# A change to a kernel

A Trainium2 kernel in Tile for eight cores. Each change is traced through the code before it is run; then its result is given, and at the end why.

## The inputs

From the reference program:

~~~python
D_MODEL = 1024
BATCH = 1
SEQ = 1024
DEPTH = 2
N_MIXERS = 2
N_META = 16
N_HEADS = 8
HEAD_DIM = D_MODEL // (2 * N_HEADS)
V_DIM = 2 * HEAD_DIM
CONV_WIDTH = 3
CONV_GROUPS = 8
D_FF = 4 * D_MODEL
Q_BLOCK = 128
RMS_EPS = 1e-6
N_ATTN_LAYERS = (DEPTH + 1) // 2
N_CONV_LAYERS = DEPTH // 2
kernel_name = 'hybrid_diffattn_shortconv_sqrelu_trunk'
_drawn_inputs = setup_float32
def setup_float32(seed: int = 0) -> dict:
    key = jax.random.key(0)
    ks = jax.random.split(key, 10)
    x = jax.random.normal(ks[0], (BATCH, SEQ, D_MODEL), jnp.float32)
    meta_tokens = jax.random.normal(ks[1], (N_META, D_MODEL), jnp.float32)
    norm_g = 1.0 + 0.05 * jax.random.normal(ks[2], (DEPTH, 4, D_MODEL), jnp.float32)
    w_in = jax.random.normal(ks[3], (DEPTH, D_MODEL, 3 * D_MODEL), jnp.float32) * D_MODEL ** -0.5
    w_out = jax.random.normal(ks[4], (DEPTH, D_MODEL, D_MODEL), jnp.float32) * D_MODEL ** -0.5
    lambda_params = 0.1 * jax.random.normal(ks[5], (N_ATTN_LAYERS, 4, HEAD_DIM), jnp.float32)
    subln_g = 1.0 + 0.05 * jax.random.normal(ks[6], (N_ATTN_LAYERS, V_DIM), jnp.float32)
    conv_w = jax.random.normal(ks[7], (N_CONV_LAYERS, CONV_WIDTH, D_MODEL), jnp.float32) * CONV_WIDTH ** -0.5
    w_up = jax.random.normal(ks[8], (DEPTH, D_MODEL, D_FF), jnp.float32) * D_MODEL ** -0.5
    w_down = jax.random.normal(ks[9], (DEPTH, D_FF, D_MODEL), jnp.float32) * D_FF ** -0.5
    return {'x': x, 'meta_tokens': meta_tokens, 'norm_g': norm_g, 'w_in': w_in, 'w_out': w_out,
            'lambda_params': lambda_params, 'subln_g': subln_g, 'conv_w': conv_w,
            'w_up': w_up, 'w_down': w_down}
def setup_float32(seed=0):
    import zlib
    import numpy as np
    out = dict(_drawn_inputs(seed))
    spreads = {}
    factors = {}
    for name, (base, spread) in spreads.items():
        noise = np.random.default_rng([zlib.crc32(name.encode()), seed]).standard_normal(out[name].shape)
        drawn = base * np.exp(spread * noise) if base else spread * noise
        out[name] = __import__('jax').numpy.asarray(drawn.astype(out[name].dtype))
    for name, factor in factors.items():
        out[name] = (out[name] * factor).astype(out[name].dtype)
    return out
def setup_inputs():
    return {k: jnp.asarray(v).astype(jnp.bfloat16) for k, v in setup_float32(0).items()}
~~~

## The kernel

This version passes the check below.

~~~python
import ml_dtypes
import numpy as np
import concourse.bass as bass
from concourse import mybir
from concourse.libnrt import CoreAddress, get_dma_mask_from_physical, logical_to_physical_core_id
F32 = mybir.dt.float32
BF = mybir.dt.bfloat16
ALU = mybir.AluOpType
ACTF = mybir.ActivationFunctionType
AX = mybir.AxisListType.X
GROUPS = [list(range(8))]
L = 1040
D = 1024
NB = 128
EPS = 1e-6
LAM0 = 0.8 - 0.6
T = 130
NBUF = 14
NPRE = 12
def sdma(a, b):
    return get_dma_mask_from_physical(logical_to_physical_core_id(a, 0), logical_to_physical_core_id(b, 0))
def input_shard_spec():
    return {}
def _consts():
    bf = ml_dtypes.bfloat16
    i = np.arange(128)
    ident = np.eye(128, dtype=np.float32)
    mq = np.where(i[None, :] > i[:, None], -1e30, 0.0)
    mt = mq.T
    ones = np.full((128, 128), 1.0 / D)
    m0 = np.where(i[:, None] >= 16, -1e30, 0.0) * np.ones((1, 128))
    cst = np.stack([ident, mq, mt, ones, m0], axis=1).astype(bf)
    pos = np.arange(L)
    hi, lo = (pos // 8) * 8, pos % 8
    kb = np.zeros((8, 33, L), np.float32)
    qb = np.zeros((8, 33, L), np.float32)
    for h in range(8):
        s = 2.0 ** -(h + 1)
        kb[h, 0], kb[h, 1], kb[h, 2], kb[h, 3], kb[h, 32] = s * hi, s * lo, 1, 1, 1
        qb[h, 0], qb[h, 1], qb[h, 2], qb[h, 3] = 1, 1, -s * hi, -s * lo
    sel = np.zeros((8, 16, 2), np.float32)
    for r in range(8):
        sel[r, 2 * r, 0] = sel[r, 2 * r + 1, 1] = 1
    return cst, kb.astype(bf), qb.astype(bf), sel.astype(bf)
def kernel(tc, ins, outs):
    nc = tc.nc
    V, A, G, PE, SP = nc.vector, nc.scalar, nc.gpsimd, nc.tensor, nc.sync
    x = ins["x"][0]
    meta, norm_g, w_in, w_out = ins["meta_tokens"], ins["norm_g"], ins["w_in"], ins["w_out"]
    w_up, w_down = ins["w_up"], ins["w_down"]
    out = outs[0][0]
    cst_np, kb_np, qb_np, sel_np = _consts()
    cst_d = nc.inline_tensor(cst_np, name="cst")
    kb_d = nc.inline_tensor(kb_np, name="kbias")
    qb_d = nc.inline_tensor(qb_np, name="qbias")
    sel_d = nc.inline_tensor(sel_np, name="selh")
    def mm(o, lhsT, rhs, start, stop):
        return PE.matmul(o, lhsT, rhs, start=start, stop=stop, skip_group_check=True)
    A.preload_act_table_set("natural_log_exp_and_others")
    def rsqrt(o, i, scale=1.0, bias=0.0):
        A.activation(o, i, ACTF.Ln, bias=bias, scale=scale)
        A.activation(o, o, ACTF.Exp, scale=-0.5)
    pers = tc.sbuf_pool(name="pers", bufs=1)
    wpool = tc.sbuf_pool(name="wpool", bufs=NBUF)
    with pers as sb, wpool as wp:
        specs = []
        def add(src):
            specs.append(src)
            return len(specs) - 1
        c_out0 = [add(w_out[0, kh * 512:(kh + 1) * 512, :].rearrange("(k p) d -> p k d", p=128)) for kh in range(2)]
        c_mlp = [[], []]
        def add_mlp(l):
            for c in range(8):
                u = add(w_up[l, :, c * 512:(c + 1) * 512].rearrange("(k p) f -> p k f", p=128))
                d = add(w_down[l, c * 512:(c + 1) * 512, :].rearrange("(k p) d -> p k d", p=128))
                c_mlp[l].append((u, d))
        add_mlp(0)
        c_in1 = []
        for half in range(2):
            c_in1.append([add(w_in[1, :, j * 1024 + half * 512: j * 1024 + half * 512 + 512].rearrange("(k p) f -> p k f", p=128)) for j in range(3)])
        c_out1 = [add(w_out[1, kh * 512:(kh + 1) * 512, :].rearrange("(k p) d -> p k d", p=128)) for kh in range(2)]
        add_mlp(1)
        wtiles = {}
        def load(i, after=None):
            if i >= len(specs) or i in wtiles:
                return
            src = specs[i]
            t = wp.tile([128, src.shape[1], src.shape[2]], BF, name="wchunk")
            d = SP.dma_start(out=t[:], in_=src)
            if after is not None:
                tc.add_manual_dep(d.ins, after.ins.name, mybir.DependencyInfo(mybir.DependencyClass.Sync, mybir.DependencyReason.DATA), reason="behind the exchange")
            wtiles[i] = t
        def done(i):
            load(i + NBUF)
        xm = sb.tile([16, D], BF, name="xm")
        cst = sb.tile([128, 5, 128], BF, name="cst_sb")
        A.dma_start(out=cst[:], in_=cst_d[:])
        A.dma_start(out=xm[:], in_=meta[:, :])
        ident, mq, mt, ones, m0 = (cst[:, i, :] for i in range(5))
        gv = sb.tile([128, 128], BF, name="gv")
        A.dma_start(out=gv[0:64, :], in_=norm_g.rearrange("l n (k p) -> (l n k) p", p=128))
        A.dma_start(out=gv[64:88, :], in_=ins["conv_w"].rearrange("l w (k p) -> (l w k) p", p=128))
        A.dma_start(out=gv[88:89, :], in_=ins["subln_g"][:, :])
        lamv = sb.tile([128, 4, 64], BF, name="lamv")
        A.dma_start(out=lamv[:], in_=ins["lambda_params"].rearrange("l a b -> l (a b)").to_broadcast([128, 256]).rearrange("p (a b) -> p a b", a=4))
        gfin = sb.tile([128, 1024], BF, name="gfin")
        gT = sb.tile([128, 89], F32, name="gT")
        hres = sb.tile([128, 8, T], F32, name="hres")
        osrc = sb.tile([128, 8, T], BF, name="osrc")
        odst = sb.tile([128, 8, T], BF, name="odst")
        nlam = sb.tile([128, 1], F32, name="nlam")
        epst = sb.tile([128, 1], F32, name="epst")
        V.memset(epst[:], EPS)
        wz = sb.tile([128, 128], BF, name="wz")
        V.memset(wz[:], 0.0)
        def gcol(l, n, k):
            i = (l * 4 + n) * 8 + k
            return gT[:, i:i + 1]
        def gblk(l, n, k0, k1, t):
            i = (l * 4 + n) * 8
            return gT[:, i + k0:i + k1].unsqueeze(2).to_broadcast([128, k1 - k0, t])
        with tc.sbuf_pool(name="pre", bufs=1) as pre, tc.sbuf_pool(name="pre2", bufs=3) as pre2, \
                tc.psum_pool(name="psS", bufs=2) as psS, tc.psum_pool(name="psT", bufs=2) as psT, \
                tc.psum_pool(name="psA", bufs=2) as psA, tc.psum_pool(name="psO", bufs=2) as psO:
            xbt = []
            xb = []
            for q in range(4):
                t = pre.tile([128, 2, D], BF, name=f"xb{q}")
                xbt.append(t)
                xb += [t[:, 0, :], t[:, 1, :]]
            for c in range(2):
                SP.dma_start(out=xbt[0][:, c, :], in_=x[128 * c:128 * c + 128, :])
            SP.dma_start(out=xbt[1][:], in_=x[256:512, :].rearrange("(b p) d -> p b d", p=128))
            pid = SP.partition_id()
            wqkv = pre.tile([128, 8, 3, 128], BF, name="wqkv")
            for j in range(3):
                SP.dma_start(out=wqkv[:, :, j, :], in_=w_in[0, :, bass.ds(pid * 128 + j * 1024, 128)].rearrange("(k p) c -> p k c", p=128))
            for q in range(2, 4):
                SP.dma_start(out=xbt[q][:], in_=x[256 * q:256 * q + 256, :].rearrange("(b p) d -> p b d", p=128))
            qa = pre.tile([128, 2, L], BF, name="qa")
            ka = pre.tile([128, 2, L], BF, name="ka")
            G.memset(qa[96:128, :, :], 0.0)
            G.memset(ka[96:128, :, :], 0.0)
            for c in range(2):
                SP.dma_start(out=qa[64:97, c, :], in_=qb_d[bass.ds(pid, 1), :, :].rearrange("o r l -> (o r) l"))
                SP.dma_start(out=ka[64:97, c, :], in_=kb_d[bass.ds(pid, 1), :, :].rearrange("o r l -> (o r) l"))
            xo = pre.tile([128, D], BF, name="xo")
            xh = pre.tile([16, D], BF, name="xh")
            sel = pre.tile([16, 2], BF, name="sel")
            for i in range(NPRE):
                load(i)
                if i == 2:
                    SP.dma_start(out=sel[:], in_=sel_d[bass.ds(pid, 1), :, :].rearrange("o r l -> (o r) l"))
                    SP.dma_start(out=xo[:], in_=x[bass.ds(pid * 128, 128), :])
                    SP.dma_start(out=xh[0:2, :], in_=meta[14:16, :])
                    for r in range(1, 8):
                        SP.dma_start(out=xh[2 * r:2 * r + 2, :], in_=x[128 * r - 2:128 * r, :])
                    SP.dma_start(out=gfin[:], in_=norm_g[1, 3:4, :].to_broadcast([128, 1024]))
            hT = pre.tile([128, 8, 8, 128], BF, name="hT")
            hm = pre.tile([128, 8, 16], BF, name="hm")
            v1 = pre.tile([128, 8, 130], BF, name="v1")
            G.memset(v1[:, :, 128:129], 1.0)
            vm = pre.tile([128, 130], BF, name="vm")
            G.memset(vm[:], 0.0)
            G.memset(vm[0:16, 128:129], 1.0)
            ss = pre.tile([128, 9], F32, name="ss")
            rsd = pre.tile([128, 9], F32, name="rsd")
            rbc = pre.tile([128, L], F32, name="rbc")
            rsb = pre.tile([128, 2, 9], BF, name="rsb")
            junk = pre.tile([128, D], BF, name="junk")
            def sumsq(xx, n, i):
                A.activation(junk[0:n, :], xx, ACTF.Square, accum_out=ss[0:n, i:i + 1])
            def xT(xx, n, dst):
                tp = psT.tile([128, 8, 128], BF, name="st")
                for k in range(8):
                    PE.transpose(tp[:, k, 0:n], xx[:, k * 128:(k + 1) * 128], ident[0:n, 0:n])
                V.tensor_copy(dst, tp[:, :, 0:n])
            def rstds(i0, i1):
                rsqrt(rsd[:, i0:i1], ss[:, i0:i1], scale=1.0 / D, bias=epst[:])
                V.tensor_copy(rsb[:, 0, i0:i1], rsd[:, i0:i1])
                V.tensor_tensor(rsb[:, 1, i0:i1], rsd[:, i0:i1], rsb[:, 0, i0:i1], ALU.subtract)
            def rbcast(i0, i1, n, c0):
                p = psA.tile([128, 512], F32, name="t1")
                for i in range(i0, i1):
                    for e in range(2):
                        mm(p[:, (i - i0) * 128:(i - i0) * 128 + n], rsb[0:n, e, i:i + 1].to_broadcast([n, 128]), ident[0:n, 0:n], e == 0, e == 1)
                m = (i1 - i0 - 1) * 128 + n
                A.activation(rbc[:, c0:c0 + m], p[:, 0:m], ACTF.Copy)
            def qkev(p, n, c0, dst, scale):
                for c in range(2):
                    pr = slice(64 * c, 64 * c + 64)
                    if scale == 1.0:
                        V.tensor_tensor(dst[0:64, c, c0:c0 + n], p[pr, 0:n], rbc[pr, c0:c0 + n], ALU.mult)
                    else:
                        V.scalar_tensor_tensor(dst[0:64, c, c0:c0 + n], p[pr, 0:n], scale, rbc[pr, c0:c0 + n], ALU.mult, ALU.mult)
            def qkmm(hf, j):
                p = psS.tile([128, 512], F32, name="s")
                for k in range(8):
                    mm(p[:], wqkv[:, k, j, :], hT[:, 4 * hf:4 * hf + 4, k, :], k == 0, k == 7)
                return p
            def qkproj(hf):
                for j, dst, scale in ((0, qa, 0.125), (1, ka, 1.0)):
                    qkev(qkmm(hf, j), 512, 16 + 512 * hf, dst, scale)
            def qkmeta():
                for j, dst, scale in ((0, qa, 0.125), (1, ka, 1.0)):
                    p = psA.tile([128, 16], F32, name="t1")
                    for k in range(8):
                        mm(p[:], wqkv[:, k, j, :], hm[:, k, :], k == 0, k == 7)
                    qkev(p, 16, 0, dst, scale)
            def vp1(b):
                for _ in vproj([b]):
                    pass
            def vproj(bs):
                for b in bs:
                    vp = psA.tile([128, 128], F32, name="t1")
                    if b < 0:
                        for k in range(8):
                            mm(vp[0:16, :], hm[:, k, :], wqkv[:, k, 2, :], k == 0, k == 7)
                        A.activation(vm[0:16, 0:128], vp[0:16, :], ACTF.Copy, scale=rsd[0:16, 4:5])
                        continue
                    for k in range(8):
                        mm(vp[:], hT[:, b, k, :], wqkv[:, k, 2, :], k == 0, k == 7)
                    i = b if b < 4 else b + 1
                    A.activation(v1[:, b, 0:128], vp[:], ACTF.Copy, scale=rsd[:, i:i + 1])
                    yield
            V.memset(ss[:], 1.0)
            jm = pre.tile([16, D], BF, name="jm")
            def warm(n):
                p = psO.tile([128, 128], F32, name="av")
                for _ in range(n):
                    mm(p[:], wz[:], wz[:], True, True)
            with tc.manual_schedule():
                warm(22)
                for i in range(4):
                    sumsq(xb[i], 128, i)
                    xT(xb[i], 128, hT[:, i])
                    if i == 1:
                        warm(8)
                        pt = psA.tile([128, 128], BF, name="t1")
                        PE.transpose(pt[:, 0:89], gv[0:89, :], ident[0:89, 0:89])
                        V.tensor_copy(gT[:], pt[:, 0:89])
                for k in range(8):
                    V.tensor_scalar(wqkv[:, k, 0, :], wqkv[:, k, 0, :], gcol(0, 0, k), None, ALU.mult)
                G.tensor_tensor(wqkv[:, :, 2, :], wqkv[:, :, 2, :], gblk(0, 0, 0, 8, 128), ALU.mult)
                warm(14)
                xT(xm[:], 16, hm[:])
                rstds(0, 4)
                pq = qkmm(0, 0)
                rbcast(0, 4, 128, 16)
                for k in range(8):
                    V.tensor_scalar(wqkv[:, k, 1, :], wqkv[:, k, 1, :], gcol(0, 0, k), None, ALU.mult)
                V.scalar_tensor_tensor(jm[:], xm[:], 1.0, xm[:], ALU.mult, ALU.mult, accum_out=ss[0:16, 4:5])
                rstds(4, 5)
                sumsq(xb[4], 128, 5)
                pk = qkmm(0, 1)
                qkev(pq, 512, 16, qa, 0.125)
                xT(xb[4], 128, hT[:, 4])
                sumsq(xb[5], 128, 6)
                qkev(pk, 512, 16, ka, 1.0)
                xT(xb[5], 128, hT[:, 5])
                rbcast(4, 5, 16, 0)
                vp1(-1)
                vp1(0)
                qkmeta()
                sumsq(xb[6], 128, 7)
                xT(xb[6], 128, hT[:, 6])
                vp1(1)
                vp1(2)
                sumsq(xb[7], 128, 8)
                xT(xb[7], 128, hT[:, 7])
                vp1(3)
                rstds(5, 9)
                lt = pre.tile([128, 2, 64], F32, name="lt")
                ls = pre.tile([128, 2], F32, name="ls")
                V.tensor_tensor(lt[:], lamv[:, 0:4:2, :], lamv[:, 1:4:2, :], ALU.mult)
                V.reduce_sum(ls[:], lt[:], axis=AX)
                A.activation(ls[:], ls[:], ACTF.Exp)
                V.tensor_tensor(nlam[:], ls[:, 0:1], ls[:, 1:2], ALU.subtract)
                V.tensor_scalar(nlam[:], nlam[:], LAM0, None, ALU.add)
            def maxpass(b):
                n, q0 = (128, 16 + 128 * b) if b >= 0 else (16, 0)
                q1 = q0 + n
                m = -(-q1 // 256)
                ed = [q1 * i // m for i in range(m + 1)]
                nm = pre2.tile([128, 2], BF, name="nm")
                nmx = pre2.tile([128, 2, 5], F32, name="nmx")
                for i in range(m):
                    k0, k1 = ed[i], ed[i + 1]
                    s = psS.tile([128, 2, 256], F32, name="s")
                    for c in range(2):
                        mm(s[0:n, c, 0:k1 - k0], qa[:, c, q0:q1], ka[:, c, k0:k1], True, k1 != q1)
                        if k1 == q1:
                            mm(s[0:n, c, q0 - k0:k1 - k0], ident[:, 0:n], mq[:, 0:n], False, True)
                    if m == 1:
                        V.tensor_reduce(nm[0:n, :], s[0:n, :, 0:k1 - k0], AX, ALU.max, negate=True)
                    else:
                        V.tensor_reduce(nmx[0:n, :, i:i + 1], s[0:n, :, 0:k1 - k0], AX, ALU.max, negate=True)
                    yield
                if m > 1:
                    V.tensor_reduce(nm[0:n, :], nmx[0:n, :, 0:m], AX, ALU.min)
                r = psA.tile([128, 2, 128], F32, name="t1")
                for c in range(2):
                    mm(r[:, c, 0:n], nm[0:n, c:c + 1].to_broadcast([n, 128]), ident[0:n, 0:n], True, True)
                A.activation(qa[96:97, :, q0:q1], r[96:97, :, 0:n], ACTF.Copy)
            pt_of = {}
            def softmax(b):
                if b < 0:
                    p = pre2.tile([16, 2, 16], BF, name="pTm")
                    pt_of[b] = p
                    st = psT.tile([16, 2, 16], F32, name="st")
                    for c in range(2):
                        mm(st[:, c, :], ka[:, c, 0:16], qa[:, c, 0:16], True, False)
                        mm(st[:, c, :], ident[0:16, 0:16], mt[0:16, 0:16], False, True)
                    A.activation(p[:], st[:], ACTF.Exp)
                    return
                q0 = 16 + 128 * b
                p = pre2.tile([128, 18, 128], BF, name="pT")
                pt_of[b] = p
                for j0 in range(0, b + 2, 2):
                    j1 = min(j0 + 2, b + 2)
                    st = psT.tile([128, 4, 128], F32, name="st")
                    for j in range(j0, j1):
                        k0 = 0 if j == 0 else 128 * j - 112
                        mask = m0 if (j == 0 and b == 0) else mt if j == b + 1 else None
                        for c in range(2):
                            o = st[:, (j - j0) * 2 + c, :]
                            mm(o, ka[:, c, k0:k0 + 128], qa[:, c, q0:q0 + 128], True, mask is None)
                            if mask is not None:
                                mm(o, ident, mask, False, True)
                    A.activation(p[:, 2 * j0:2 * j1, :], st[:, 0:2 * (j1 - j0), :], ACTF.Exp)
                    yield
            st_of = {}
            def av1(b):
                n = 128 if b >= 0 else 16
                p = pt_of[b]
                o = psO.tile([128, 2, 129], F32, name="av")
                for c in range(2):
                    if b < 0:
                        mm(o[0:n, c, :], p[:, c, :], vm[0:16, 0:129], True, True)
                        continue
                    mm(o[:, c, :], p[:, c, :], vm[:, 0:129], True, False)
                    for j in range(b + 1):
                        mm(o[:, c, :], p[:, 2 * j + 2 + c, :], v1[:, j, 0:129], False, j == b)
                    yield
                r = pre2.tile([128, 2], F32, name="r")
                V.reciprocal(r[0:n, :].unsqueeze(2), o[0:n, :, 128:129])
                V.tensor_tensor(r[0:n, 1:2], r[0:n, 1:2], nlam[0:n, :], ALU.mult)
                t = pre2.tile([128, 128], F32, name="t")
                A.activation(t[0:n, :], o[0:n, 1, 0:128], ACTF.Copy, scale=r[0:n, 1:2])
                yield
                ob = pre2.tile([128, 128], F32, name="ob")
                V.scalar_tensor_tensor(ob[0:n, :], o[0:n, 0, 0:128], r[0:n, 0:1], t[0:n, :], ALU.mult, ALU.subtract)
                st_of[b] = (t, ob)
            def av2(b):
                n = 128 if b >= 0 else 16
                t, ob = st_of[b]
                os_ = pre2.tile([128, 1], F32, name="os")
                A.activation(t[0:n, :], ob[0:n, :], ACTF.Square, accum_out=os_[0:n, :])
                rsqrt(os_[0:n, :], os_[0:n, :], scale=1.0 / 128, bias=epst[0:n, :])
                yield
                on = pre2.tile([128, 128], BF, name="on")
                V.tensor_scalar(on[0:n, :], ob[0:n, :], os_[0:n, :], 1.0 - LAM0, ALU.mult, ALU.mult)
                yield
                tp = psA.tile([128, 128], BF, name="t1")
                PE.transpose(tp[:, 0:n], on[0:n, :], ident[0:n, 0:n])
                yield
                if b >= 0:
                    V.tensor_scalar(osrc[:, b, 2:130], tp[:], gT[:, 88:89], None, ALU.mult)
                if b < 7:
                    V.tensor_scalar(osrc[:, b + 1, 0:2], tp[:, n - 2:n], gT[:, 88:89], None, ALU.mult)
            def run(*gens):
                gens = [iter(g) for g in gens]
                while gens:
                    for g in list(gens):
                        try:
                            next(g)
                        except StopIteration:
                            gens.remove(g)
            def qkgen():
                rbcast(5, 9, 128, 528)
                for j, dst, scale in ((0, qa, 0.125), (1, ka, 1.0)):
                    p = psO.tile([128, 512], F32, name="av")
                    for k in range(8):
                        mm(p[:], wqkv[:, k, j, :], hT[:, 4:8, k, :], k == 0, k == 7)
                        if k % 2:
                            yield
                    qkev(p, 512, 528, dst, scale)
            def resid():
                for i in range(3):
                    k0, k1 = 3 * i, min(3 * i + 3, 8)
                    pr = psS.tile([128, 3, T], F32, name="s")
                    for k in range(k0, k1):
                        mm(pr[:, k - k0, 2:T], xo[:, k * 128:(k + 1) * 128], ident, True, True)
                        mm(pr[:, k - k0, 0:2], xh[:, k * 128:(k + 1) * 128], sel[:], True, True)
                    if i == 1:
                        A.activation(hres[:, k0:k1, :], pr[:, 0:k1 - k0, :], ACTF.Copy)
                    else:
                        V.tensor_copy(hres[:, k0:k1, :], pr[:, 0:k1 - k0, :])
                    yield
            order = [0, 1, 2, 3, 7, 6, 5, 4, -1]
            side = {0: qkgen(), 3: vproj([4, 5]), 4: vproj([6, 7])}
            run(maxpass(order[0]))
            for i in range(11):
                gens = []
                if i < 9:
                    gens.append(softmax(order[i]))
                if i + 1 < 9:
                    gens.append(maxpass(order[i + 1]))
                if 1 <= i < 10:
                    gens.append(av1(order[i - 1]))
                if 2 <= i:
                    gens.append(av2(order[i - 2]))
                if i in side:
                    gens.append(side[i])
                run(*gens)
            run(resid())
        with tc.collective(replica_groups=GROUPS, shared_outs=[odst[:]], sems=1) as cc:
            (recv,) = cc.sems
            inc = cc.remote_dma_broadcast_einops(odst[:], osrc[:], remote_sem=recv, rearrange="R p S f -> S p R f")
            cc.wait_inc(recv, inc, acquire=[odst[:]])
            a2a_trig = cc.last_trigger
        for i in range(NPRE, NBUF):
            load(i, a2a_trig)
        with tc.sbuf_pool(name="post", bufs=1) as po, tc.sbuf_pool(name="post2", bufs=3) as po2, tc.sbuf_pool(name="post3", bufs=6) as po3, \
                tc.psum_pool(name="psAcc", bufs=1) as psAcc, tc.psum_pool(name="psU", bufs=4) as psU, \
                tc.psum_pool(name="psM", bufs=1) as psM:
            def accs():
                return [psAcc.tile([128, 3 if i < 2 else 2, T], F32, name=f"acc{i}") for i in range(3)]
            def acc(ts, d, n):
                return ts[d // 3][:, d % 3, 0:n]
            def meansq(src, n, name):
                ms = psM.tile([128, T], F32, name="ms")
                sq = po.tile([128, 8, T], BF, name="sq")
                for i in range(3):
                    k0, k1 = 3 * i, min(3 * i + 3, 8)
                    A.activation(sq[:, k0:k1, 0:n], src(i), ACTF.Square)
                    for k in range(k0, k1):
                        mm(ms[:, 0:n], ones, sq[:, k, 0:n], k == 0, k == 7)
                return ms
            def warm(n):
                p = psU.tile([128, T], F32, name="u")
                for _ in range(n):
                    mm(p[:, 0:128], wz[:], wz[:], True, True)
            def boundary(ts, n, l, ng, l2, ng2, e2, hold, hnew, hb):
                gg = po2.tile([128, 8], F32, name="gg")
                i1, i2 = (l * 4 + ng) * 8, (l2 * 4 + ng2) * 8
                V.tensor_tensor(gg[:], gT[:, i1:i1 + 8], gT[:, i2:i2 + 8], ALU.mult)
                hg = po.tile([128, 8, T], BF, name="hg")
                rstdb = po.tile([128, T], BF, name="rstdb")
                G.tensor_tensor(hg[:, :, 0:n], hold, gblk(l2, ng2, 0, 8, n), ALU.mult)
                mg = po.tile([128, 8, T], F32, name="mg")
                mgg = po.tile([128, 8, T], BF, name="mgg")
                rstd = po.tile([128, T], F32, name="rstd")
                ms = psM.tile([128, T], F32, name="ms")
                sq = po.tile([128, 8, T], BF, name="sq")
                rb = lambda a, b: rstd[:, 0:n].unsqueeze(1).to_broadcast([128, b - a, n])
                rbb = lambda a, b: rstdb[:, 0:n].unsqueeze(1).to_broadcast([128, b - a, n])
                blk = [(0, 3), (3, 6), (6, 8)]
                def amul(ks):
                    for k in ks:
                        A.activation(mg[:, k, 0:n], ts[k // 3][:, k % 3, 0:n], ACTF.Copy, scale=gcol(l, ng, k))
                with tc.manual_schedule(engines={mybir.EngineType.DVE, mybir.EngineType.Activation, mybir.EngineType.PE, mybir.EngineType.Pool}):
                    for i, (k0, k1) in enumerate(blk):
                        A.activation(sq[:, k0:k1, 0:n], ts[i][:, 0:k1 - k0, 0:n], ACTF.Square)
                        for k in range(k0, k1):
                            mm(ms[:, 0:n], ones, sq[:, k, 0:n], k == 0, k == 7)
                    warm(22)
                    def gmul(i):
                        k0, k1 = blk[i]
                        V.tensor_tensor(mgg[:, k0:k1, 0:n], ts[i][:, 0:k1 - k0, 0:n], gg[:, k0:k1].unsqueeze(2).to_broadcast([128, k1 - k0, n]), ALU.mult)
                    gmul(0)
                    gmul(1)
                    amul((0,))
                    if e2 is None:
                        gmul(2)
                        A.activation(rstd[:, 0:n], ms[:, 0:n], ACTF.Ln, bias=epst[:])
                    else:
                        V.tensor_tensor(rstd[:, 0:n], ms[:, 0:n], e2[:, 0:n], ALU.add)
                        A.activation(rstd[:, 0:n], rstd[:, 0:n], ACTF.Ln)
                        gmul(2)
                    A.activation(rstdb[:, 0:n], rstd[:, 0:n], ACTF.Exp, scale=-0.5)
                    A.activation(rstd[:, 0:n], rstd[:, 0:n], ACTF.Exp, scale=-0.5)
                    amul((1, 2, 3, 4, 5, 6, 7))
                    for E, k0, k1 in ((V, 0, 1), (G, 7, 8), (V, 1, 3), (V, 3, 5), (V, 5, 7)):
                        E.tensor_tensor(mgg[:, k0:k1, 0:n], mgg[:, k0:k1, 0:n], rbb(k0, k1), ALU.mult)
                        E.tensor_tensor(hb[:, k0:k1, 0:n], mgg[:, k0:k1, 0:n], hg[:, k0:k1, 0:n], ALU.add)
                    for E, k0, k1 in ((V, 0, 3), (G, 5, 8), (V, 3, 5)):
                        E.tensor_tensor(mg[:, k0:k1, 0:n], mg[:, k0:k1, 0:n], rb(k0, k1), ALU.mult)
                        E.tensor_tensor(hnew[:, k0:k1, 0:n], mg[:, k0:k1, 0:n], hold[:, k0:k1, :], ALU.add)
            def mlp_e2(h, n):
                ms = meansq(lambda i: h[:, 3 * i:min(3 * i + 3, 8), 0:n], n, "m2")
                e2 = po.tile([128, T], F32, name="e2")
                V.tensor_scalar(e2[:, 0:n], ms[:, 0:n], EPS, None, ALU.add)
                V.scalar_tensor_tensor(e2[:, 0:n], e2[:, 0:n], EPS, e2[:, 0:n], ALU.mult, ALU.mult)
                return e2
            def mlp(l, n, hb, down, side=None):
                pend, late = [], []
                for c in range(8):
                    iu, idn = c_mlp[l][c]
                    if c == 2 and side is not None:
                        side()
                    for f in range(4):
                        u = psU.tile([128, T], F32, name="u")
                        for k in range(8):
                            mm(u[:, 0:n], wtiles[iu][:, k, f * 128:(f + 1) * 128], hb[:, k, 0:n], k == 0, k == 7)
                        a2 = po3.tile([128, T], BF, name="a2")
                        ru = po2.tile([128, T], F32, name="ru")
                        A.activation(ru[:, 0:n], u[:, 0:n], ACTF.Relu)
                        V.tensor_tensor(a2[:, 0:n], ru[:, 0:n], ru[:, 0:n], ALU.mult)
                        if pend:
                            p0 = pend.pop(0)
                            down([p0], None)
                            if p0[1] == 3:
                                done(p0[3])
                        pend.append((c, f, a2, idn))
                        if c == 7 and f < 3:
                            late += pend
                            pend = []
                    done(iu)
                late += pend
                down(late, True)
                done(late[0][3])
            every = po.tile([128, 8, D], BF, name="every")
            ts = accs()
            warm(6)
            for d0, d1 in ((0, 3), (3, 6), (6, 8)):
                for h in range(8):
                    w = wtiles[c_out0[h // 4]]
                    for d in range(d0, d1):
                        mm(acc(ts, d, T), w[:, h % 4, d * 128:(d + 1) * 128], odst[:, h, :], h == 0 and d == d0, h == 7)
            for i in c_out0:
                done(i)
            h1 = po.tile([128, 8, T], F32, name="h1")
            hb = po.tile([128, 8, T], BF, name="hb")
            boundary(ts, T, 0, 1, 0, 2, None, hres[:], h1, hb)
            ts0 = accs()
            def down0(items, last):
                for d0, d1 in ((0, 3), (3, 6), (6, 8)):
                    for c, f, a2, idn in items:
                        for d in range(d0, d1):
                            mm(acc(ts0, d, T), wtiles[idn][:, f, d * 128:(d + 1) * 128], a2[:], c == 0 and f == 0 and d == d0, c == 7 and f == 3)
            late_e2 = []
            def side0():
                late_e2.append(mlp_e2(h1, T))
                G.memset(every[:, 1:8, :], 0.0)
            mlp(0, T, hb, down0, side0)
            e2 = late_e2[0]
            h2 = po.tile([128, 8, T], F32, name="h2")
            hb1 = po.tile([128, 8, T], BF, name="hb")
            boundary(ts0, T, 0, 3, 1, 0, e2, h1[:], h2, hb1)
            N1 = 128
            gy = po.tile([128, 8, N1], BF, name="gy")
            ts1 = accs()
            call = po.tile([128, 8, T], F32, name="call")
            ball = po.tile([128, 8, N1], F32, name="ball")
            rs = po.tile([128, T], F32, name="rs")
            rs2 = po.tile([128, T], F32, name="rs2")
            def gates(i):
                half, f = i // 4, i % 4
                ps = []
                for j in (1, 2, 0):
                    u = psU.tile([128, T], F32, name="u")
                    w = wtiles[c_in1[half][j]]
                    for k in range(8):
                        mm(u[:], w[:, k, f * 128:(f + 1) * 128], hb1[:, k, :], k == 0, k == 7)
                    ps.append(u)
                A.activation(call[:, i, :], ps[0][:], ACTF.Copy)
                V.tensor_tensor(call[:, i, :], call[:, i, :], ps[1][:], ALU.mult)
                A.activation(ball[:, i, :], ps[2][:, 2:T], ACTF.Copy)
                if f == 3:
                    for j in range(3):
                        done(c_in1[half][j])
            def conv(i):
                cu = po2.tile([128, T], F32, name="cu")
                V.tensor_tensor(cu[:], call[:, i, :], rs2[:], ALU.mult)
                y = po2.tile([128, N1], F32, name="y")
                cw = lambda j: gT[:, 64 + j * 8 + i:64 + j * 8 + i + 1]
                V.tensor_scalar(y[:], cu[:, 2:T], cw(2), None, ALU.mult)
                V.scalar_tensor_tensor(y[:], cu[:, 1:T - 1], cw(1), y[:], ALU.mult, ALU.add)
                V.scalar_tensor_tensor(y[:], cu[:, 0:T - 2], cw(0), y[:], ALU.mult, ALU.add)
                bg = po2.tile([128, N1], F32, name="bg")
                G.tensor_tensor(bg[:], ball[:, i, :], rs[:, 2:T], ALU.mult)
                G.tensor_tensor(gy[:, i, :], bg[:], y[:], ALU.mult)
            gates(0)
            gates(1)
            ms = meansq(lambda i: h2[:, 3 * i:min(3 * i + 3, 8), :], T, "m3")
            rsqrt(rs[:], ms[:], bias=epst[:])
            V.tensor_tensor(rs2[:], rs[:], rs[:], ALU.mult)
            conv(0)
            conv(1)
            for i in range(2, 8):
                gates(i)
                conv(i)
            for k0, k1, grp in ((0, 6, ((0, 8),)), (6, 8, ((0, 3), (3, 6), (6, 8)))):
                for d0, d1 in grp:
                    for k in range(k0, k1):
                        w = wtiles[c_out1[k // 4]]
                        for d in range(d0, d1):
                            mm(acc(ts1, d, N1), w[:, k % 4, d * 128:(d + 1) * 128], gy[:, k, :], k == 0 and d % 3 == 0, k == 7)
            for i in c_out1:
                done(i)
            h3 = po.tile([128, 8, T], F32, name="h3")
            hb2 = po.tile([128, 8, T], BF, name="hb")
            boundary(ts1, N1, 1, 1, 1, 2, None, h2[:, :, 2:T], h3, hb2)
            ht = po.tile([128, D], F32, name="ht")
            et = po.tile([128, 1], F32, name="et")
            jk = po.tile([128, D], BF, name="jk")
            def residual():
                h3b = po.tile([128, 8, N1], BF, name="h3b")
                G.tensor_copy(h3b[:], h3[:, :, 0:N1])
                hp = psU.tile([128, 8, 128], BF, name="u")
                for k in range(8):
                    PE.transpose(hp[:, k, :], h3b[:, k, :], ident)
                A.activation(ht[:].rearrange("p (k c) -> p k c", k=8), hp[:], ACTF.Copy)
                A.activation(jk[:], ht[:], ACTF.Square, accum_out=et[:])
                V.tensor_scalar(et[:], et[:], 1.0 / D, EPS, ALU.mult, ALU.add)
                V.scalar_tensor_tensor(et[:], et[:], EPS, et[:], ALU.mult, ALU.mult)
            yt = [psAcc.tile([128, 512 if i == 0 else 256], F32, name=f"acc{i}") for i in range(3)]
            ya = [yt[0][:, 0:256], yt[0][:, 256:512], yt[1][:], yt[2][:]]
            def down1(items, last):
                def part(q, its):
                    for c, f, a2, idn in its:
                        first = c == 0 and f == 0
                        if q == 0 and not last:
                            mm(yt[0][:], a2[:, 0:N1], wtiles[idn][:, f, 0:512], first, False)
                        elif q != 1 or last:
                            mm(ya[q], a2[:, 0:N1], wtiles[idn][:, f, q * 256:q * 256 + 256], first, c == 7 and f == 3)
                if last:
                    part(0, items[:-1])
                    part(1, items[:-1])
                    part(0, items[-1:])
                    part(1, items[-1:])
                    part(2, items)
                    part(3, items)
                else:
                    for q in range(4):
                        part(q, items)
            yg = po.tile([128, D], F32, name="yg")
            ob = po.tile([128, D], BF, name="ob")
            sy = po.tile([128, 4], F32, name="sy")
            rt = po.tile([128, 1], F32, name="rt")
            NP = 4
            cols = D // NP
            mlp(1, N1, hb2, down1, residual)
            with tc.collective(replica_groups=GROUPS, shared_outs=[every[:]], sems=NP) as cc:
                with tc.manual_schedule(engines={mybir.EngineType.DVE, mybir.EngineType.Activation}):
                    def sq(i):
                        A.activation(jk[:, i * 256:i * 256 + 256], ya[i], ACTF.Square, accum_out=sy[:, i:i + 1])
                    def gm(a, b, src):
                        V.tensor_tensor(yg[:, a:b], src, gfin[:, a:b], ALU.mult)
                    def fin(i):
                        sl = slice(i * cols, i * cols + cols)
                        V.scalar_tensor_tensor(ob[:, sl], yg[:, sl], rt[:], ht[:, sl], ALU.mult, ALU.add)
                    sq(0)
                    sq(1)
                    V.reduce_sum(rt[:], sy[:, 0:2], axis=AX)
                    V.tensor_scalar(rt[:], rt[:], 1.0 / D, et[:], ALU.mult, ALU.add)
                    gm(0, 256, ya[0])
                    sq(2)
                    V.scalar_tensor_tensor(rt[:], sy[:, 2:3], 1.0 / D, rt[:], ALU.mult, ALU.add)
                    sq(3)
                    gm(256, 512, ya[1])
                    A.activation(rt[:], sy[:, 3:4], ACTF.Ln, bias=rt[:], scale=1.0 / D)
                    A.activation(rt[:], rt[:], ACTF.Exp, scale=-0.5)
                    fin(0)
                    fin(1)
                    gm(512, 768, ya[2])
                    fin(2)
                    gm(768, 1024, ya[3])
                    fin(3)
                for arm in tc.SwitchCoreId([mybir.EngineType.Pool], n=128):
                    me = arm.logical % 8
                    root = arm.logical - me
                    if me:
                        dst = CoreAddress.from_physical(logical_to_physical_core_id(root, 0))
                        for i in range(NP):
                            sl = slice(i * cols, i * cols + cols)
                            cc.remote_dma(every[:, me, sl], ob[:, sl], remote_sem=cc.sems[i], pid=dst.pnc, routing_id=dst.rid, dma_engine_mask=sdma(root + me, root))
                    else:
                        cc.wait_entry_barrier(synchronizes=[])
                        for i in range(NP):
                            sl = slice(i * cols, i * cols + cols)
                            cc.wait_inc(cc.sems[i], sum(bin(sdma(root + r, root)).count("1") for r in range(1, 8)), acquire=[every[:, :, sl]])
            SP.dma_start(out=out[0:128, :], in_=ob[:])
            for i in range(NP):
                sl = slice(i * cols, i * cols + cols)
                SP.dma_start(out=out.rearrange("(r p) d -> p r d", p=128)[:, 1:8, sl], in_=every[:, 1:8, sl])
~~~

## The check

Each version is built for the chip and then run in the instruction-level simulator with its race detector on. The run must end, and the outputs must be finite and agree with the reference within bounds. A version can fail by a data race, a semaphore race, a deadlock, NaN or inf, wrong values, a read of memory that it has not written, or a refusal by the build. The simulator fills memory that was never written with NaN and refuses most reads of bytes that still belong to an earlier tile. Tile gives a tile its slot at its first write; tiles of one tag take their slots in the order in which the code first writes them, while other ready work may be reordered; a deadlock over slots is found when the kernel is built.

## Change 1, to the kernel above

~~~diff
--- before.py
+++ after.py
@@ -16,7 +16,7 @@
 LAM0 = 0.8 - 0.6
 T = 130
 NBUF = 14
-NPRE = 12
+NPRE = 13
 def sdma(a, b):
     return get_dma_mask_from_physical(logical_to_physical_core_id(a, 0), logical_to_physical_core_id(b, 0))
 def input_shard_spec():
@@ -40,7 +40,7 @@
         qb[h, 0], qb[h, 1], qb[h, 2], qb[h, 3] = 1, 1, -s * hi, -s * lo
     sel = np.zeros((8, 16, 2), np.float32)
     for r in range(8):
-        sel[r, 2 * r, 0] = sel[r, 2 * r + 1, 1] = 1
+        sel[r, r, 0] = sel[r, 8 + r, 1] = 1
     return cst, kb.astype(bf), qb.astype(bf), sel.astype(bf)
 def kernel(tc, ins, outs):
     nc = tc.nc
@@ -149,12 +149,15 @@
             sel = pre.tile([16, 2], BF, name="sel")
             for i in range(NPRE):
                 load(i)
+                xr = x.rearrange("(r p) d -> r p d", p=128)
                 if i == 2:
                     SP.dma_start(out=sel[:], in_=sel_d[bass.ds(pid, 1), :, :].rearrange("o r l -> (o r) l"))
                     SP.dma_start(out=xo[:], in_=x[bass.ds(pid * 128, 128), :])
-                    SP.dma_start(out=xh[0:2, :], in_=meta[14:16, :])
-                    for r in range(1, 8):
-                        SP.dma_start(out=xh[2 * r:2 * r + 2, :], in_=x[128 * r - 2:128 * r, :])
+                elif i in (3, 4):
+                    SP.dma_start(out=xh[8 * i - 23:8 * i - 16, :], in_=xr[0:7, 123 + i, :])
+                elif i in (5, 6):
+                    SP.dma_start(out=xh[8 * i - 40:8 * i - 39, :], in_=meta[9 + i:10 + i, :])
+                elif i == 7:
                     SP.dma_start(out=gfin[:], in_=norm_g[1, 3:4, :].to_broadcast([128, 1024]))
             hT = pre.tile([128, 8, 8, 128], BF, name="hT")
             hm = pre.tile([128, 8, 16], BF, name="hm")
@@ -359,7 +362,7 @@
                 rsqrt(os_[0:n, :], os_[0:n, :], scale=1.0 / 128, bias=epst[0:n, :])
                 yield
                 on = pre2.tile([128, 128], BF, name="on")
-                V.tensor_scalar(on[0:n, :], ob[0:n, :], os_[0:n, :], 1.0 - LAM0, ALU.mult, ALU.mult)
+                st_of["on"] = V.tensor_scalar(on[0:n, :], ob[0:n, :], os_[0:n, :], 1.0 - LAM0, ALU.mult, ALU.mult)
                 yield
                 tp = psA.tile([128, 128], BF, name="t1")
                 PE.transpose(tp[:, 0:n], on[0:n, :], ident[0:n, 0:n])
@@ -418,9 +421,8 @@
             (recv,) = cc.sems
             inc = cc.remote_dma_broadcast_einops(odst[:], osrc[:], remote_sem=recv, rearrange="R p S f -> S p R f")
             cc.wait_inc(recv, inc, acquire=[odst[:]])
-            a2a_trig = cc.last_trigger
         for i in range(NPRE, NBUF):
-            load(i, a2a_trig)
+            load(i, st_of["on"])
         with tc.sbuf_pool(name="post", bufs=1) as po, tc.sbuf_pool(name="post2", bufs=3) as po2, tc.sbuf_pool(name="post3", bufs=6) as po3, \
                 tc.psum_pool(name="psAcc", bufs=1) as psAcc, tc.psum_pool(name="psU", bufs=4) as psU, \
                 tc.psum_pool(name="psM", bufs=1) as psM:
@@ -681,7 +683,8 @@
                         for i in range(NP):
                             sl = slice(i * cols, i * cols + cols)
                             cc.wait_inc(cc.sems[i], sum(bin(sdma(root + r, root)).count("1") for r in range(1, 8)), acquire=[every[:, :, sl]])
-            SP.dma_start(out=out[0:128, :], in_=ob[:])
+            for i in range(2):
+                A.dma_start(out=out[0:128, i * 512:i * 512 + 512], in_=ob[:, i * 512:i * 512 + 512])
             for i in range(NP):
                 sl = slice(i * cols, i * cols + cols)
                 SP.dma_start(out=out.rearrange("(r p) d -> p r d", p=128)[:, 1:8, sl], in_=every[:, 1:8, sl])
~~~

### Trace

1. The hunks in order.
- `NPRE = 13` moves one weight load into the prologue (pool `wpool`, tag "wchunk", 14 slots).
- `_consts` alters `sel`: `sel[r, r, 0] = sel[r, 8 + r, 1] = 1`.
- The prologue loop builds `xr` and fills `xh` with four DMAs at i = 3, 4, 5, 6 instead of eight at i = 2. `gfin` moves to i = 7.
- `av2` stores the handle of its `V.tensor_scalar` in `st_of["on"]`.
- `a2a_trig` goes; `load(i, st_of["on"])` uses the stored handle.
- The output of rows 0..127 becomes two `A.dma_start` halves of 512 columns.

2. Who writes `xh`, and is every row written? The tile is [16, 1024].
- i = 3: `8*3-23` = 1 to `8*3-16` = 8, so rows 1..7, from `xr[0:7, 126, :]`.
- i = 4: rows 9..15, from `xr[0:7, 127, :]`.
- i = 5: `40-40` = 0 to 1, so row 0, from `meta[14:15]`.
- i = 6: rows 8 to 9, so row 8, from `meta[15:16]`.

The union is 0, 1..7, 8, 9..15: all sixteen, each once. With `NPRE` = 13 the loop reaches i = 12, so i = 3 to 7 all occur. No two DMAs overlap and no row keeps the NaN fill.

3. Do the rows mean what `sel` now expects? `xr` maps token 128r+p to [r, p]. Row 1 of `xh` holds token 126, which is 128*1-2; row 7 holds 6*128+126 = 894 = 128*7-2. Row 9 holds 127 = 128*1-1; row 15 holds 895. Rows 0 and 8 hold meta 14 and 15.

In `resid`, `mm(pr[:, k - k0, 0:2], xh[...], sel[:])` contracts over 16 rows. For core 0, column 0 picks row 0 (meta 14) and column 1 row 8 (meta 15). For core 3, column 0 picks row 3 (token 382) and column 1 row 11 (token 383). For core 7, rows 7 and 15 give tokens 894 and 895. The previous layout gave the same two tokens per core from rows 2r and 2r+1, so `hres[:, :, 0:2]` keeps its values.

4. Are the shapes legal? `xh[1:8, :]` is [7, 1024] and `xr[0:7, 126, :]` is [7, 1024] with a row step of 128*1024 elements in DRAM. A partition start of 1 or 9 is an SBUF-side DMA, stepping partitions in dim 0 only; by the Trainium skill's DMA page that is the dim which carries the partition, and an outer count of 7 merely confines the copy to 7 engines. The completion still counts to 16. `sel` stays [8, 16, 2], so `sel_d[bass.ds(pid, 1), :, :]` still yields [16, 2].

5. Does anything read `xh`, `sel`, `xo` or `gfin` before its write? `resid()` comes after the attention loop and `gfin` is read in `gm` at the end. All writes precede in code, so Tile's dependencies attach.

6. Weight slots. The prologue calls `load(0)` to `load(12)`: thirteen tiles, slots 0..12. After the exchange `range(13, 14)` calls `load(13)` only: the fourteenth slot, never used before, so no release is needed. The first later load is `done(0)`, giving `load(14)`, which takes the slot freed by chunk 0. The tag's first writes stay 0, 1, 2 and so on. `if i >= len(specs) or i in wtiles` keeps each index single. The pool's size is fixed by `NBUF`, so no bytes are added.

7. Is `st_of["on"]` defined at `load(13, ...)`, and which handle is it? `av2(order[i - 2])` runs for i = 2 to 10; the first stores for block 0, a middle trip at i = 6 for block 7, the last at i = 10 for `order[8]` = -1. `run` drains all generators, so the key exists. The other keys of `st_of` are integers -1..7, so `t, ob = st_of[b]` cannot hit the string. `load` uses `after.ins.name`, the attribute which `d.ins` takes from `SP.dma_start`; that `V.tensor_scalar` returns the same kind of handle is not printed, but nothing printed speaks against it.

8. Could the new dependency close a cycle? `load(13)` on SP waits for a Vector instruction. That instruction needs `ob` and `os_`, which come from attention data, whose SP loads are earlier in code and wait on no weight slot. SP work after it needs releases of chunks consumed only after the exchange. The Vector instruction needs nothing from chunk 13, whose reader is in `mlp(0, ...)`. The edge runs one way.

9. What did the removed edge protect? Its reason was "behind the exchange": the load followed the broadcast trigger. The load writes only its fresh slot and reads a weight input; the broadcast reads `osrc` and writes `odst`. The bytes are disjoint, and the matmuls' read of `odst` is ordered by `cc.wait_inc(recv, inc, acquire=[odst[:]])`, which remains. Only bandwidth sharing changes. No transpose DMA is present to meet the remote writes.

10. The tail. The two halves read `ob` columns 0..511 and 512..1023 and write matching columns of `out[0:128]`; together they cover 1024 columns. `fin(0)`, `fin(1)` write the first half and `fin(2)`, `fin(3)` the second, on Vector; Tile supplies those waits. ACT is an HWDGE issuer and both sides are bf16, so no cast is asked of it. The Activation work ends with the `Exp` on `rt`, which precedes `fin(0)`, so a blocked ACT queue holds back nothing that Vector needs. On non-root cores `cc.remote_dma` also reads `ob`; two reads do not conflict. The SP stores write rows from 128 on, disjoint from `out[0:128]`.

11. Weighing. No step leaves a fault: the row permutation in `xh` and the one in `sel` match, coverage is complete, and the slot order is intact. The riskiest new access is the load of chunk 13 that no longer follows the broadcast; its untouched fourteenth slot under `NBUF = 14` closes it. The remaining doubt is the handle type of a Vector instruction in the manual dependency. The forecast is a pass.

Verdict before the run: it passes the check (chance of passing: 91 in 100).

### Result

The version passed the check.

## Why change 1 passed

A near version read memory that it had not written, or went out of bounds:

~~~text
concourse.bass_interp.WorkerFailure: Worker process crashed during simulation: 1 (exit code 1), 2 (exit code 1), 3 (exit code 1), 4 (exit code 1), 5 (exit code 1), 6 (exit code 1), 7 (exit code 1), 8 (exit code 1)
Worker 1 raised ValueError: xh_163: access pattern [[2048, 7], [1, 2048]] at element offset 2048, with 2-byte elements, spans bytes [0, 4096) of each partition, counted from the tensor's first byte there, but the tensor's bytes there are [0, 2048). On trn2 a run past the end does not wrap into the next partition: it lands on whatever is allocated after the tensor in the same one. Keep the access inside the tensor, or allocate one tensor that covers the whole range
[cut]
~~~

From that version to this one:

~~~diff
--- before.py
+++ after.py
@@ -41,5 +41,5 @@
     sel = np.zeros((8, 16, 2), np.float32)
     for r in range(8):
-        sel[r, 2 * r, 0] = sel[r, 2 * r + 1, 1] = 1
+        sel[r, r, 0] = sel[r, 8 + r, 1] = 1
     return cst, kb.astype(bf), qb.astype(bf), sel.astype(bf)
 def kernel(tc, ins, outs):
@@ -150,9 +150,13 @@
             for i in range(NPRE):
                 load(i)
+                xr = x.rearrange("(r p) d -> r p d", p=128)
                 if i == 2:
                     SP.dma_start(out=sel[:], in_=sel_d[bass.ds(pid, 1), :, :].rearrange("o r l -> (o r) l"))
                     SP.dma_start(out=xo[:], in_=x[bass.ds(pid * 128, 128), :])
-                    SP.dma_start(out=xh[0:2, :], in_=meta[14:16, :])
-                    SP.dma_start(out=xh[2:16, :].rearrange("(r p) d -> r p d", p=2), in_=x.rearrange("(r p) d -> r p d", p=128)[0:7, 126:128, :])
+                elif i in (3, 4):
+                    SP.dma_start(out=xh[8 * i - 23:8 * i - 16, :], in_=xr[0:7, 123 + i, :])
+                elif i in (5, 6):
+                    SP.dma_start(out=xh[8 * i - 40:8 * i - 39, :], in_=meta[9 + i:10 + i, :])
+                elif i == 7:
                     SP.dma_start(out=gfin[:], in_=norm_g[1, 3:4, :].to_broadcast([128, 1024]))
             hT = pre.tile([128, 8, 8, 128], BF, name="hT")
~~~

The change could most easily have broken in the destination of the halo rows. The near version wrote `xh[2:16, :].rearrange("(r p) d -> r p d", p=2)` in one DMA. Its message shows the pattern `[[2048, 7], [1, 2048]]` at element offset 2048: dim 0 steps two rows of 1024, and the pair of rows has merged into a run of 2048 elements. That run is 4096 bytes against a row of 2048, so its second half lies past the tensor in the same partition.

The deciding rule is in the message and on the skill pages for SBUF and DMA: partitions come from dim 0 alone, and a later step stays inside the partition.

This version groups the rows by position within the pair. `xh[8 * i - 23:8 * i - 16, :]` is rows 1..7, then 9..15. Each is a plain slice whose dim 0 steps one row and whose run is 1024 elements; the skip over 128 tokens stays in `xr`, in DRAM. Rows 0 and 8 come from `meta`.

The new order needs `sel[r, r, 0] = sel[r, 8 + r, 1] = 1`. Core r then picks rows r and 8+r, the same two tokens as rows 2r and 2r+1 held before.

On a chip. No chip run of this version is shown, and a pass in the simulator leaves that open.

The trace in hindsight. The forecast was right. Steps 2 to 4 decided it: all sixteen rows are written once, the selector matches them, and the partitions step in dim 0. Recounting gives the same rows and the same tokens, 126, 382, 894 and 895.

Step 7 left open whether `V.tensor_scalar` returns a handle with `.ins`; the run settles that it does. Step 10 rests partly on the dtype of the output, which is not printed, although the former `SP.dma_start` of `ob` was also an HWDGE copy. Step 8's claim that the new edge runs one way is borne out by the build.

To carry over. When several small SBUF loads are merged into one DMA, write out the destination pattern and check that only dim 0 moves between partitions and that each run fits one row. If rows are regrouped to achieve that, check the consumer's selector against the new order, row by row.
